# A change to a kernel

A Trainium2 kernel in raw Bass. Each change is traced through the code before it is run; then its result is given, and at the end why.

## The inputs

From the reference program:

~~~python
D_MODEL = 1024
BATCH = 1
SEQ = 512
DEPTH = 2
GRID_W = 64
CTX_LEN = 256
HEAD_DIM = 64
ATT_HEADS = (D_MODEL // 2) // HEAD_DIM
ATT_KV_HEADS = ATT_HEADS // 4
ATT_GROUP = ATT_HEADS // ATT_KV_HEADS
ATT_WIDTH = ATT_HEADS * HEAD_DIM
KV_WIDTH = ATT_KV_HEADS * HEAD_DIM
WINDOW = 128
BLOCK = 128
ROPE_BASE = 10000.0
RWKV_HEADS = (D_MODEL // 2) // HEAD_DIM
RWKV_WIDTH = RWKV_HEADS * HEAD_DIM
DECAY_LORA = 64
ICLR_LORA = 64
GATE_LORA = 128
MLP_HIDDEN = 4 * D_MODEL
N_EVEN = (DEPTH + 1) // 2
N_ODD = DEPTH // 2
NORM_EPS = 1e-6
GN_EPS = 64e-5
ATT_SPLITS = (ATT_WIDTH, KV_WIDTH, KV_WIDTH)
RWKV_SPLITS = (RWKV_WIDTH, RWKV_WIDTH, RWKV_WIDTH, DECAY_LORA, DECAY_LORA, ICLR_LORA, ICLR_LORA, GATE_LORA)
ATT_IN_WIDTH = ATT_WIDTH + 2 * KV_WIDTH
RWKV_IN_WIDTH = 3 * RWKV_WIDTH + 2 * DECAY_LORA + 2 * ICLR_LORA + GATE_LORA
AB_IN_WIDTH = ATT_IN_WIDTH + RWKV_IN_WIDTH
MIX_WIDTH = ATT_WIDTH + RWKV_WIDTH
F32 = jnp.float32
_drawn_inputs = setup_inputs
def setup_inputs(seed: int = 0) -> dict:
    key = jax.random.key(seed)
    ks = jax.random.split(key, 26)
    D = D_MODEL
    def nrm(k, shape, s):
        return jax.random.normal(k, shape, F32) * s
    return {
        'x': nrm(ks[0], (BATCH, SEQ, D), 1.0),
        'c': nrm(ks[1], (BATCH, D), 1.0),
        'ctx': nrm(ks[2], (BATCH, CTX_LEN, D), 1.0),
        'c_ctx': nrm(ks[3], (D,), 1.0),
        'mod_w': nrm(ks[4], (DEPTH, D, 6 * D), 0.5 * D ** -0.5),
        'mod_b': nrm(ks[5], (DEPTH, 6 * D), 0.02),
        'norm_g': 1.0 + nrm(ks[6], (DEPTH, 4, D), 0.02),
        'mlp_w1': nrm(ks[7], (DEPTH, D, MLP_HIDDEN), D ** -0.5),
        'mlp_w2': nrm(ks[8], (DEPTH, MLP_HIDDEN, D), MLP_HIDDEN ** -0.5),
        'ab_w_in': nrm(ks[9], (N_EVEN, D, AB_IN_WIDTH), D ** -0.5),
        'ab_w_out': nrm(ks[10], (N_EVEN, MIX_WIDTH, D), MIX_WIDTH ** -0.5),
        'att_sink': nrm(ks[11], (N_EVEN, ATT_HEADS), 0.5),
        'rwkv_mu': jax.random.uniform(ks[12], (N_EVEN, RWKV_IN_WIDTH), F32, 0.0, 1.0),
        'rwkv_w0': nrm(ks[13], (N_EVEN, 2, RWKV_WIDTH), 0.5),
        'rwkv_w2': nrm(ks[14], (N_EVEN, 2, DECAY_LORA, RWKV_WIDTH), 0.5 * DECAY_LORA ** -0.5),
        'rwkv_a0': nrm(ks[15], (N_EVEN, 2, RWKV_WIDTH), 0.5),
        'rwkv_a2': nrm(ks[16], (N_EVEN, 2, ICLR_LORA, RWKV_WIDTH), 0.5 * ICLR_LORA ** -0.5),
        'rwkv_g2': nrm(ks[17], (N_EVEN, GATE_LORA, RWKV_WIDTH), GATE_LORA ** -0.5),
        'rwkv_kk': 0.85 + nrm(ks[18], (N_EVEN, RWKV_WIDTH), 0.05),
        'rwkv_ka': 1.0 + nrm(ks[19], (N_EVEN, RWKV_WIDTH), 0.05),
        'rwkv_rk': nrm(ks[20], (N_EVEN, RWKV_HEADS, HEAD_DIM), 0.1),
        'rwkv_ln_w': 1.0 + nrm(ks[21], (N_EVEN, RWKV_WIDTH), 0.02),
        'rwkv_ln_b': nrm(ks[22], (N_EVEN, RWKV_WIDTH), 0.02),
        'conv_w_in': nrm(ks[23], (N_ODD, D, 3 * D), D ** -0.5),
        'conv_w': nrm(ks[24], (N_ODD, 3, D), 3.0 ** -0.5),
        'conv_w_out': nrm(ks[25], (N_ODD, D, D), D ** -0.5),
    }
def setup_inputs(seed=0):
    import zlib
    import numpy as np
    out = dict(_drawn_inputs(seed))
    spreads = {}
    factors = {'norm_g': 2.715,
     'att_sink': 64.0,
     'rwkv_w2': 2.894,
     'rwkv_kk': 61.21,
     'rwkv_ka': 2.758,
     'rwkv_ln_w': 38.814,
     'rwkv_ln_b': 34.924}
    for name, (base, spread) in spreads.items():
        noise = np.random.default_rng([zlib.crc32(name.encode()), seed]).standard_normal(out[name].shape)
        drawn = base * np.exp(spread * noise) if base else spread * noise
        out[name] = __import__('jax').numpy.asarray(drawn.astype(out[name].dtype))
    for name, factor in factors.items():
        out[name] = (out[name] * factor).astype(out[name].dtype)
    return out
~~~

## The kernel

This version passes the check below. Parts that the changes do not touch are left out, as marked.

~~~python
_PRM = [("modb0", 48), ("modb1", 48), ("g00", 8), ("g01", 8), ("g02", 8), ("g03", 8), ("g10", 8), ("g11", 8),
        ("g12", 8), ("g13", 8), ("mu", 15), ("w0", 8), ("a0", 8), ("kk", 4), ("ka", 4), ("rk", 4), ("lnw", 4),
        ("lnb", 4), ("cw", 24), ("sink", 8), ("c", 16)]
_CST = [("ident", 128), ("ones", 128), ("onesh", 128), ("scan", 768), ("upper", 64), ("upper_eq", 64), ("lower", 64),
        ("lvl1", 64), ("lvl1t", 64), ("eye64", 64), ("lvl", 5 * 64)]
_CSA = [("rot", 128), ("sel", 512), ("cos", 512), ("sin", 512), ("band_lo", 128), ("band_hi", 128)]
def _columns(table):
    at, out = 0, {}
    for name, n in table:
        out[name] = (at, n)
        at += n
    return out, at
# ... lines 13 to 39 left out
def build(nc, A):
# ... lines 41 to 45 left out
    MUL, ADD, SUB, MAX, MIN = ALU.mult, ALU.add, ALU.subtract, ALU.max, ALU.min
    P = 128
    T = A["x"].shape[2]
    C = A["ctx"].shape[2]
# ... lines 50 to 56 left out
    Q = 64
    G = 2 * N // P
    GD = N // P
# ... lines 60 to 71 left out
    def sb(stack, name, shape, dt=F32):
        return stack.enter_context(nc.sbuf_tensor(own(name), shape, dt))
    def sems(stack, *names):
        return [stack.enter_context(nc.semaphore(own(n))) for n in names]
# ... lines 76 to 92 left out
    psum = [top.enter_context(nc.psum_tensor(f"bank{i}", [P, 1024], F32)) for i in range(4)]
    def bank(i, lo=0, hi=512):
        return psum[i // 2][:, (i % 2) * 512 + lo:(i % 2) * 512 + hi]
# ... lines 96 to 120 left out
    def keep_warm(n, out, width=512):
        for _ in range(n):
            nc.tensor.matmul(out[:, 0:width], K("ones"), cst[:, 0:width], start=True, stop=True)
# ... lines 124 to 131 left out
    def act_hi(act, n, W, up=0):
# ... lines 133 to 135 left out
        nc.scalar.activation(W[0][n % 2][:], raw[n % 2][:], ACT.Copy).then_inc(hi_ready[n % 2], 1)
# ... lines 137 to 177 left out
    both = ((lambda s, m: 2 * (2 * s + m), (C, N)), (lambda s, m: 2 * (2 * s + m) + 1, (0, C)))
    with ExitStack() as st:
# ... lines 180 to 183 left out
        S = sems(st, "const_in", "x_in", "csig", "cs_ready", "eps_ready", "mod_ready", "sq_ready", "sq_used",
                 "ssum_done", "root_ready", "row_copied", "col_done", "hf_ready", "hs_ready", "hhi_ready", "h_even",
                 "h_odd", "dve_chain")
# ... lines 187 to 190 left out
        with nc.Block() as block:
# ... lines 192 to 202 left out
            def _(act):
# ... lines 204 to 219 left out
                for i in range(S_IN // 2):
                    for s in range(2):
                        act.wait_ge(mod_used[s], i + 1)
                    nc.scalar.activation(rows[:, 512 * i:512 * (i + 1)], bank(4 + i)[0:2], ACT.Copy)\
                        .then_inc(row_copied, 1)
                act.wait_ge(mod_ready, 1)
                for k in range(KT):
# ... lines 227 to 233 left out
                    if odd:
                        i.then_inc(hs_ready, 1)
                        act.wait_ge(hs_ready, k // 2 + 1)
                        i = nc.scalar.activation(hT[0][:, k], hf[k % 4], ACT.Copy)
# ... lines 238 to 240 left out
            def _(pe):
                def modulation(n):
                    pe.wait_ge(raw_loaded[n % 2], 16 * (n // 2 + 1))
                    at = (n % 2) * 256
                    for k in range(KT):
                        last = nc.tensor.matmul(bank(4 + n // 2, at, at + 256)[0:2], cs[:, k, :], raw[n % 2][:, k, :],
# ... lines 247 to 264 left out
                keep_warm(6, bank(6))
# ... lines 266 to 268 left out
            def _(dve):
# ... lines 270 to 279 left out
                link(nc.vector.tensor_tensor(mod0[:], bank(1, 0, 32).rearrange("p (m c) -> p m c", c=2),
                                             R("modb0", 0, 16).unsqueeze(2).to_broadcast([P, 16, 2]), ADD))
                dve.sem_inc(mod_ready, 1)
                for c in range(2):
                    link(nc.vector.scalar_tensor_tensor(nsc[:, c, :], mod0[:, 8:16, c], 1.0, R("g00"), ADD, MUL))
# ... lines 285 to 292 left out
                for k in range(0, KT, 2):
# ... lines 294 to 297 left out
                    for c, lo, hi in streams:
                        i = nc.vector.scalar_tensor_tensor(hT[1][:, k, lo:hi], hf[k % 4][:, lo:hi],
                                                           mod0[:, k, c:c + 1], hT[0][:, k, lo:hi].bitcast(F32), ADD,
# ... lines 301 to 311 left out
    with ExitStack() as st:
# ... lines 313 to 315 left out
        S = sems(st, "later_in", "mus_ready", "pad_ready", "pad_used", "mixed", "dve_chain")
# ... lines 317 to 321 left out
        def acc(n, m, lo, hi):
            t = psum[2 * (n % 2) + m]
            return t[:, 512 + lo:512 + hi] if lo < C else t[:, lo - C:hi - C]
        with clear_then_block(S) as block:
# ... lines 326 to 352 left out
            def _(act):
                for n in range(S_IN, S_MOD):
                    for m in range(2):
# ... lines 356 to 362 left out
                        if t < 6:
                            for lo, hi in segs:
                                i = nc.scalar.activation(d[:, lo - first:hi - first], acc(n, m, lo, hi), ACT.Copy)
                        else:
# ... lines 367 to 371 left out
                            for lo, hi in segs:
                                o = 1 + 2 * (lo > 0)
                                i = nc.scalar.activation(pad[j % 2][:, o + lo:o + hi], acc(n, m, lo, hi), ACT.Copy)
                            i.then_inc(pad_ready, 1)
                            for lo, hi in segs:
                                i = nc.scalar.activation(d[:, lo - first:hi - first], acc(n, m, lo, hi), ACT.Copy,
# ... lines 378 to 385 left out
            def _(dve):
# ... lines 387 to 390 left out
                link(nc.vector.tensor_scalar(mus[:, 0, :], R("mu"), -1.0, 1.0, MUL, ADD))
                dve.sem_inc(mus_ready, 1)
                for j in range(15):
# ... lines 394 to 400 left out
                    link(nc.vector.tensor_tensor(nb[:, a:N + 2], pad[j % 2][:, a:N + 2],
                                                 pad[j % 2][:, a + 2:N + 4], ADD))
                    dve.sem_inc(pad_used, 1)
                    dve.wait_ge(tile_free[n % 2][m], nth(n))
                    for lo, hi in segs:
                        o = 2 * (lo > 0)
                        i = nc.vector.scalar_tensor_tensor(d[:, lo - first:hi - first], nb[:, o + lo:o + hi],
                                                           mus[:, 1, j:j + 1], d[:, lo - first:hi - first], MUL, ADD)
# ... lines 409 to 412 left out
    with ExitStack() as st:
        sq = [sb(st, f"ksq{i}", [P, N]) for i in range(2)]
        S = sems(st, "ksq_ready", "knorm_sum", "knorm_used", "vt_done", "dve_chain")
        ksq_ready, knorm_sum, knorm_used, vt_done, dve_chain = S
        with clear_then_block(S) as block:
            @block.tensor
            def _(pe):
                for g in range(GD):
                    last = nc.tensor.transpose(psum[3][:, g * P:(g + 1) * P], kvT[:, 1, g * P:(g + 1) * P], K("ident"))
                last.then_inc(vt_done, 1)
                for p in range(PAIRS):
# ... lines 424 to 426 left out
                    for lo, hi in ((0, 512), (512, N)):
                        last = nc.tensor.matmul(psum[1 + p % 2][:, lo:hi], K("onesh"), sq[p % 2][:, lo:hi],
# ... lines 429 to 431 left out
            def _(act):
                for p in range(PAIRS):
                    act.wait_ge(knorm_sum, p + 1)
                    nc.scalar.activation(nrm[:, p, :], psum[1 + p % 2][:, 0:N], ACT.Sqrt).then_inc(knorm_used, 1)
                act.wait_ge(vt_done, 1)
                nc.scalar.activation(vtok[:].rearrange("p g c -> p (g c)"), psum[3][:, 0:N], ACT.Copy)
# ... lines 438 to 450 left out
    with ExitStack() as st:
# ... lines 452 to 461 left out
        S = sems(st, "sel_ready", "kd_done", "q_done", "kd_ready", "q_ready", "vs_ready", "s_done", "banded",
                 "max_ready", "exp_ready", "pt_done", "pt_ready", "o_done", "o_ready", "ot_done", "inv_ready",
             "dve_chain")
# ... lines 465 to 467 left out
        NU = len(units)
        SLICE = PAIRS * N // (2 * NU)
# ... lines 470 to 478 left out
        with nc.Fori(0, 2) as kv:
            with clear_then_block(S) as block:
                @block.scalar
                def _(act):
                    nc.scalar.activation(selS[:].rearrange("p a c -> p (a c)"),
                                         csa[:, bass.ds(csa_at["sel"][0] + kv * 256, 256)], ACT.Copy)\
                        .then_inc(sel_ready, 1)
                    nc.scalar.activation(vS[:], vtok[:, :, bass.ds(kv * HD, HD)], ACT.Copy).then_inc(vs_ready, 1)
                    act.wait_ge(kd_done, 1)
                    nc.scalar.activation(kd[:, 0:C], psum[0][:, 0:C], ACT.Copy).then_inc(sel_ready, 1)
                    def exponentials(u):
# ... lines 490 to 496 left out
                        nc.scalar.activation(pr[u % 2][:, 0:width(u)], psum[u % 2][:, 0:width(u)], ACT.Exp,
# ... lines 498 to 501 left out
                    def transposed(u):
# ... lines 503 to 506 left out
                        i = nc.scalar.activation(pt[u % 2][:, 0:min(n, 4) * P], bank(4 + u % 2, 0, min(n, 4) * P),
                                                 ACT.Copy)
                        if n == 5:
                            i = nc.scalar.activation(pt[u % 2][:, 4 * P:5 * P], transposed_at(u, 4), ACT.Copy)
# ... lines 511 to 517 left out
                def _(pool):
                    for u in range(NU):
                        pool.wait_ge(inv_ready, u + 1)
                        at = bass.ds(kv * (NU * SLICE) + u * SLICE, SLICE)
                        nc.gpsimd.tensor_tensor(kk_flat[:, at], kk_flat[:, at], nrm_flat[:, at], MUL)
                @block.tensor
                def _(pe):
                    pe.wait_ge(sel_ready, 1)
                    for lo, hi in ((0, C), (C, 512), (512, N)):
                        nc.tensor.matmul(psum[0][:, lo:hi], selS[:, 0, :], kvT[:, 0, lo:hi], start=True, stop=True)
                    for a, lo, hi in ((0, C, 512), (256, 512, N)):
                        last = nc.tensor.matmul(psum[1][:, a:a + hi - lo], selS[:, 1, :], kvT[:, 0, lo:hi],
# ... lines 530 to 535 left out
                    keep_warm(6, bank(6))
                    def scores(u):
                        i, b, h = units[u]
                        r = slice(h * HD, (h + 1) * HD)
# ... lines 540 to 543 left out
                        t = psum[u % 2]
                        nc.tensor.matmul(t[:, 0:C], lhs, kd[r, 0:C], start=True, stop=True)
                        at = C + js[0] * P
                        n0 = min(len(js) * P, 512 - C)
                        last = nc.tensor.matmul(t[:, C:C + n0], lhs, kd[r, at:at + n0], start=True, stop=True)
                        if len(js) == 3:
                            last = nc.tensor.matmul(t[:, 512:512 + P], lhs, kd[r, at + n0:at + n0 + P], start=True,
# ... lines 551 to 566 left out
                    keep_warm(4, bank(6))
                    for u in range(NU):
                        if u in (1, 2):
                            keep_warm(2, bank(7))
# ... lines 571 to 595 left out
                def _(dve):
# ... lines 597 to 603 left out
                    nc.vector.tensor_tensor(tmp[0][:], psum[0][:, C:N], KA("cos"), MUL)
                    link(nc.vector.tensor_tensor(tmp[1][:], psum[1][:, 0:T], KA("sin"), MUL))
                    link(nc.vector.tensor_tensor(kd[:, C:N], tmp[0][:], tmp[1][:], ADD))
                    dve.sem_inc(kd_ready, 1)
                    for i in range(2):
# ... lines 609 to 611 left out
                        link(nc.vector.tensor_tensor(qs[i][:], tmp[0][:], tmp[1][:], ADD))
                        dve.sem_inc(q_ready, 1)
                    bands = [1]
                    def maximum(u):
                        i, b, h = units[u]
                        e, t = u % 4, psum[u % 2]
                        dve.wait_ge(s_done, u + 1)
                        for c, j in enumerate(keys(b)):
                            if j != b:
                                a = C + c * P
                                nc.vector.tensor_tensor(t[:, a:a + P], t[:, a:a + P],
                                                        KA("band_lo" if j < b else "band_hi"), ADD)\
# ... lines 624 to 626 left out
                        link(nc.vector.reduce_max(mx[:, e:e + 1], t[:, 0:width(u)], AX.X))
# ... lines 628 to 630 left out
                    def denominator(u):
                        e = u % 4
                        dve.wait_ge(exp_ready, 2 * u + 2)
                        link(nc.vector.tensor_tensor(den[:, e:e + 1], rs[:, e:e + 1], es[:, e:e + 1], ADD))
# ... lines 635 to 657 left out
    ND = N // Q
    TURNS = (S_OUT - S_MOD) // PAIRS // 2
    WARM = 192
    LVL = 5
# ... lines 662 to 672 left out
    with nc.Fori(0, PAIRS) as p:
        with ExitStack() as st:
# ... lines 675 to 682 left out
            with clear_then_block(S) as block:
                @block.tensor
                def _(pe):
                    pe.wait_ge(lw_in, 1)
                    for kind in range(2):
                        for d in range(2):
                            r = slice(d * HD, (d + 1) * HD)
                            for lo, hi in ((0, 512), (512, N)):
                                last = nc.tensor.matmul(psum[2 * kind + d][:, lo:hi], lws[r, kind, :],
# ... lines 692 to 695 left out
                    keep_warm(5, bank(7))
                    pe.wait_ge(bsum_in, 1)
                    nc.tensor.matmul(bank(0), K("onesh"), bb[:, 0, 0:T], start=True, stop=True).then_inc(bsum_done, 1)
                    keep_warm(2, bank(7))
                @block.scalar
                def _(act):
                    nc.scalar.activation(lws[:], lw[:, p], ACT.Copy).then_inc(lw_in, 1)
                    for kind, (dst, bias) in enumerate(((sg, "w0"), (al, "a0"))):
                        for d in range(2):
                            act.wait_ge(lora_done, 2 * kind + d + 1)
                            nc.scalar.activation(dst[:, d, :], psum[2 * kind + d][:, 0:N], ACT.Sigmoid,
# ... lines 707 to 711 left out
                    nc.scalar.activation(rS[:], rT[:, p, :], ACT.Copy)
                    nc.scalar.activation(kkS[:], kkT[:, p, :], ACT.Copy).then_inc(own_ready, 1)
                    act.wait_ge(exc_ready, 1)
                    nc.scalar.activation(Pv[:], sg[:], ACT.Exp, scale=-DECAY).then_inc(exp_ready, 1)
                    nc.scalar.activation(vs[:, 0, :], vT[:, p, :], ACT.Copy).then_inc(vs_ready, 1)
                    act.wait_ge(vs_ready, 1)
                    nc.scalar.activation(vs[:, 1, 0:C], vs[:, 0, 0:C][:, ::-1], ACT.Copy)
                    nc.scalar.activation(vs[:, 1, C:N], vs[:, 0, C:N][:, ::-1], ACT.Copy).then_inc(vs_ready, 1)
# ... lines 720 to 728 left out
                def _(dve):
                    link = Chain(dve, dve_chain)
                    dve.wait_ge(sig_ready, 2)
                    nc.vector.tensor_tensor_scan(cum[:, 0, :], K("scan"), sg[:, 0, :], 0.0, MUL, ADD)
                    nc.vector.tensor_tensor_scan(cum[:, 1, :][:, ::-1], K("scan"), sg[:, 1, :][:, ::-1], 0.0, MUL,
                                                 ADD).then_inc(cum_ready, 1)
                    ka = prm[:, bass.ds(prm_at["ka"][0] + p, 1)]
                    link(nc.vector.tensor_scalar(oka[:], ka, -1.0, 1.0, MUL, ADD))
                    dve.wait_ge(sig_ready, 4)
                    link(nc.vector.tensor_scalar(kp[:], al[:], ka, oka[:], MUL, ADD))
# ... lines 739 to 758 left out
                    link(nc.vector.tensor_tensor(bb[:, 1, 0:T], kp[:, 0, C:N], kp[:, 1, C:N], ADD))
# ... lines 760 to 771 left out
        with ExitStack() as st:
            att_, btt, ktt, vtt = (sb(st, n, [P, G, P]) for n in ("at_tok", "b_tok", "k_tok", "v_tok"))
            LT, X, XT, W1, MT = (sb(st, n, [P, 2 * G, Q]) for n in ("LT", "X", "XT", "W1", "MT"))
# ... lines 775 to 777 left out
            F, E, GP, U = LT, X, MT, W1
            S = sems(st, "t_done", "t_ready", "pk_done", "lt_done", "l_done", "rb_done", "pk_used", "lt_used",
                     "l_used", "rb_used", "x0_ready", "x0t_done", "xt0_ready", "x_ready", "xt_ready", "tr_done",
                     "w_done", "w_ready", "xx_done", "me_done", "me_ready", "fg_done", "fg_ready",
                     "u_done", "u_ready", "zp_done", "z_ready", "y_done", "dve_chain", "mprod_ready",
                     "mod_done")
            (t_done, t_ready, pk_done, lt_done, l_done, rb_done, pk_used, lt_used, l_used, rb_used, x0_ready, x0t_done,
             xt0_ready, x_ready, xt_ready, tr_done, w_done, w_ready,
             xx_done, me_done, me_ready, fg_done, fg_ready, u_done, u_ready, zp_done, z_ready, y_done, dve_chain,
             mprod_ready, mod_done) = S
            msum = [t[:].rearrange("p d n -> p (d n)") for t in (kt, vs)]
            NBT = 3
            def half(i):
                return slice(i * Q, (i + 1) * Q)
# ... lines 792 to 802 left out
            def cols(i, b):
                return bank(i).rearrange("p (k j) -> p k j", j=Q)
# ... lines 805 to 808 left out
            def by_head(t, k0, k1):
                return t[:, k0:k1, :].rearrange("p (g h) j -> p h g j", h=2)
            with clear_then_block(S) as block:
# ... lines 812 to 819 left out
                def _(pe):
                    def transposes(src, b, out):
                        for g in range(4 * b, 4 * b + 4):
                            at = (g - 4 * b) * P
                            i = nc.tensor.transpose(out[:, at:at + P],
                                                    src[:, 2 * g:2 * g + 2, :].rearrange("p k j -> p (k j)"),
                                                    K("ident"))
                        return i
                    def first_transposes(b):
                        pe.wait_ge(x0_ready, b + 1)
                        if b:
                            pe.wait_ge(xt0_ready, b)
                        transposes(X, b, bank(5)).then_inc(x0t_done, 1)
                    for b in range(NBT):
# ... lines 834 to 840 left out
                                       kt[:, g // GD, (g % GD) * P:(g % GD + 1) * P],
                                       vs[:, g // GD, (g % GD) * P:(g % GD + 1) * P])[i]
                                last = nc.tensor.transpose(bank(i, (g - 4 * b) * P, (g - 4 * b + 1) * P), src,
                                                           K("ident"))
                        last.then_inc(t_done, 1)
                        if b:
                            pe.wait_ge(pk_used, b)
                        for g, h, c in units(b):
                            at = 512 * h + (g - 4 * b) * P
                            w = 2 if is_lat(g) else 1
                            t0 = (g % GD) * P + c * Q
                            last = nc.tensor.matmul(psum[3][half(c), at:at + w * Q], kt[half(h), g // GD, t0:t0 + Q],
                                                    AR[half(h), g, 0:w, half(c)], start=True, stop=True)
                        last.then_inc(pk_done, 1)
                        if b:
                            pe.wait_ge(lt_used, b)
                        keep_warm(1, bank(4), WARM)
                        for g, c, h in by_rows(b):
                            t0, at = (g % GD) * P + c * Q, (2 * (g - 4 * b) + c) * Q
                            last = nc.tensor.matmul(bank(4, at, at + Q)[half(h)], bt[half(h), g // GD, t0:t0 + Q],
                                                    AR[half(h), g, 0, half(c)], start=True, stop=True)
                        last.then_inc(lt_done, 1)
                        pe.wait_ge(t_ready, b + 1)
                        keep_warm(1, bank(2), WARM)
                        for g, c, h in by_rows(b):
                            if is_lat(g):
                                t0, at = (g % GD) * P + c * Q, (g - 4 * b) * Q
                                last = nc.tensor.matmul(bank(2 + h, at, at + Q)[half(c)],
                                                        bt[half(h), g // GD, t0:t0 + Q], AR[half(h), g, 1, half(c)],
                                                        start=True, stop=True)
                        last.then_inc(rb_done, 1)
                        for g, c, h in by_rows(b):
                            t0, at = (g % GD) * P + c * Q, (2 * (g - 4 * b) + c) * Q
                            last = nc.tensor.matmul(bank(0, at, at + Q)[half(h)], AR[half(h), g, 0, half(c)],
                                                    bt[half(h), g // GD, t0:t0 + Q], start=True, stop=True)
                        last.then_inc(l_done, 1)
                        if b:
                            first_transposes(b - 1)
                        keep_warm(1, bank(1))
# ... lines 880 to 888 stand in the diff
                                pe.wait_ge(x_ready, NBT * (lv - 1) + b + 1)
                            else:
                                pe.wait_ge(*((l_used, NBT), (rb_used, NBT), (xt0_ready, NBT))[b])
                                if b:
                                    keep_warm(2, bank(2 * b))
                            for g, c, h in by_rows(b):
                                n, at = 2 * g + c, (g - 4 * b) * Q
# ... lines 896 to 919 stand in the diff
                        for g, h, c in units(b):
                            k = 2 * g + h
                            nc.tensor.matmul(bank(2 * b, (k - 8 * b) * Q, (k - 8 * b + 1) * Q)[half(c)],
                                             MT[half(c), k, :], vtt[half(c), g, h * Q:(h + 1) * Q], start=True,
                                             stop=True)
                        keep_warm(1, bank(2 * b + 1), WARM)
                        for g, h, c in units(b):
                            k, n = 2 * g + h, 2 * g + c
                            last = nc.tensor.matmul(by_chunk(n, b)[half(h)],
                                                    att_[half(c), g, h * Q:(h + 1) * Q], XT[half(c), k, :],
                                                    start=True, stop=True)
                        last.then_inc(me_done, 1)
                    for b in range(NBT):
                        pe.wait_ge(me_ready, b + 1)
                        keep_warm(1, bank(2 * b), 256)
                        for g, h, c in units(b):
                            k = 2 * g + h
                            nc.tensor.matmul(bank(2 * b, (k - 8 * b) * Q, (k - 8 * b + 1) * Q)[half(c)],
                                             XT[half(c), k, :], F[half(c), k, :], start=True, stop=True)
                        if b == 0:
                            pe.wait_ge(me_ready, NBT)
                        if b == 2:
                            pe.wait_ge(fg_ready, 1)
                        keep_warm(1, bank(2 * b + 1), WARM)
                        for g, h, c in units(b):
                            n = 2 * g + c
                            last = nc.tensor.matmul(by_chunk(n, b)[half(h)],
                                                    ktt[half(c), g, h * Q:(h + 1) * Q],
                                                    vtt[half(c), g, h * Q:(h + 1) * Q], start=True, stop=True)
                        last.then_inc(fg_done, 1)
                    pe.wait_ge(fg_ready, NBT - 1)
                    keep_warm(2, bank(2))
                    pe.wait_ge(fg_ready, NBT)
                    def state_out(s):
                        for d in range(2):
                            n, at = ND * d + s, (s - C // Q) * Q
                            for h in range(2):
                                nc.tensor.matmul(bank(2 + d, at, at + Q)[half(h)], Z[half(h), d, s, :],
                                                 AR[half(h), n // 2, 1, half(n % 2)], start=True, stop=True)
                    def own_out(s):
                        for d in range(2):
                            n = ND * d + s
                            g, c = n // 2, n % 2
                            at = (4 * d + (s - C // Q) // 2) * Q
                            for h in range(2):
                                o = bank(4 + c, at, at + Q)[half(h)]
                                nc.tensor.matmul(o, U[half(c), 2 * g + h, :], RBT[half(c), lat(2 * g + h), :],
                                                 start=True, stop=False)
                                last = nc.tensor.matmul(o, vtt[half(c), g, h * Q:(h + 1) * Q],
                                                        RKT[half(c), lat(2 * g + h), :], start=False, stop=True)
                        return last
                    for s in range(ND):
                        pe.wait_ge(z_ready, s + 1)
                        for d in range(2):
                            n = ND * d + s
                            for h in range(2):
                                at = (2 * (s % 2) + d) * Q
                                last = nc.tensor.matmul(bank(6 + h, at, at + Q)[half(n % 2)], E[half(h), n, :],
                                                        Z[half(h), d, s, :], start=True, stop=True)
                        last.then_inc(u_done, 1)
                        keep_warm(1, bank((s + 1) % 2), 256)
                        if s >= C // Q:
                            state_out(s)
                        pe.wait_ge(u_ready, s + 1)
                        for d in range(2):
                            n = ND * d + s
                            g, c = n // 2, n % 2
                            for h in range(2):
                                last = nc.tensor.matmul(bank(s % 2, d * Q, (d + 1) * Q)[half(h)],
                                                        btt[half(c), g, h * Q:(h + 1) * Q], U[half(c), 2 * g + h, :],
                                                        start=True, stop=True)
                        last.then_inc(zp_done, 1)
                        keep_warm(1, bank((s + 1) % 2), 256)
                        if s >= C // Q:
                            last = own_out(s)
                    last.then_inc(y_done, 1)
                    for s in range(2):
                        pe.wait_ge(mod_used[s], TURNS * p + (S_IN // 2 + TURNS))
                    pe.wait_ge(z_ready, ND + 1)
                    for t in range(TURNS):
                        for s in range(2):
                            for m in range(2):
                                at = 4 * t + 2 * s + m
                                last = nc.tensor.matmul(bank(0, at, at + 1),
                                                        msum[s][:, 256 * t + m * P:256 * t + (m + 1) * P],
                                                        K("ones", 0, 1), start=True, stop=True)
                    last.then_inc(mod_done, 1)
                    keep_warm(4, bank(1))
                @block.scalar
                def _(act):
                    def first_xt(b):
                        act.wait_ge(x0t_done, b + 1)
                        nc.scalar.activation(XT[:, 8 * b:8 * b + 8, :], cols(5, b), ACT.Copy).then_inc(xt0_ready, 1)
                    for b in range(NBT):
                        act.wait_ge(t_done, b + 1)
                        for i, dst in enumerate((att_, btt, ktt, vtt)):
                            j = nc.scalar.activation(dst[:, 4 * b:4 * b + 4, :],
                                                     bank(i).rearrange("p (g c) -> p g c", c=P), ACT.Copy)
                        j.then_inc(t_ready, 1)
# ... lines 1019 to 1029 stand in the diff
                        for c in range(2):
                            i = nc.scalar.activation(of_chunks(E, b)[:, :, c, :],
                                                     chunk_bank(b, c).rearrange("p (g j) -> p g j", j=Q), ACT.Copy)
                        i.then_inc(me_ready, 1)
                @block.gpsimd
                def _(pool):
                    pool.wait_ge(pk_done, NBT)
                    with pool.Fori(0, TURNS) as t:
                        for s in range(2):
                            n = S_MOD + s
                            r = raw[n % 2]
                            pool.wait_ge(raw_loaded[n % 2], 16 * TURNS * p + 16 * t + 16 * (n // 2 + 1))
                            nc.gpsimd.tensor_tensor(r[:], r[:], cs[:, :, 0].unsqueeze(2).to_broadcast([P, KT, 256]),
                                                    MUL).then_inc(mprod_ready, 1)
                            for i, w in enumerate((4, 2)):
                                pool.wait_ge(mprod_ready, 6 * t + (3 * s + i + 1))
                                nc.gpsimd.tensor_tensor(r[:, 0:w, :], r[:, 0:w, :], r[:, w:2 * w, :], ADD)\
                                    .then_inc(mprod_ready, 1)
                            pool.wait_ge(mprod_ready, 6 * t + (3 * s + 3))
                            nc.gpsimd.tensor_tensor(msum[s][:, bass.ds(256 * t, 256)], r[:, 0, :], r[:, 1, :], ADD)\
                                .then_inc(mod_used[n % 2], 1)
                @block.vector
                def _(dve):
                    link = Chain(dve, dve_chain)
                    def wide(name, n, lo=0, hi=None):
                        return K(name, lo, hi).unsqueeze(1).to_broadcast([P, n, Q])
                    def wide2(name, n):
                        return K(name).unsqueeze(1).unsqueeze(1).to_broadcast([P, 2, n, Q])
                    nc.vector.memset(Z[:, :, 0, :], 0.0)
                    for b in range(NBT):
                        k0, k1 = lat_blocks(b)
                        g0, g1 = k0 // 2 - 4 * b, k1 // 2 - 4 * b
                        k = slice(8 * b, 8 * b + 8)
                        pp = psum[3][:, :].rearrange("p (h g j) -> p h g j", h=2, j=P)
                        dve.wait_ge(pk_done, b + 1)
                        nc.vector.tensor_tensor(by_head(RKT, lat(k0), lat(k1 - 1) + 1), pp[:, :, g0:g1, Q:P],
                                                wide2("upper_eq", g1 - g0), MUL)
                        nc.vector.tensor_tensor(by_head(MT, 8 * b, 8 * b + 8), pp[:, :, :, 0:Q], wide2("upper", 4),
                                                MUL).then_inc(pk_used, 1)
                        dve.wait_ge(lt_done, b + 1)
                        nc.vector.tensor_tensor(LT[:, k, :], cols(4, b), wide("upper", 8), MUL).then_inc(lt_used, 1)
                        dve.wait_ge(rb_done, b + 1)
                        rb = psum[1][:, :].rearrange("p (h w) -> p h w", h=2)[:, :, g0 * Q:g1 * Q]\
                            .rearrange("p h (g j) -> p h g j", j=Q)
                        nc.vector.tensor_tensor(by_head(RBT, lat(k0), lat(k1 - 1) + 1), rb,
                                                wide2("upper_eq", g1 - g0), MUL).then_inc(rb_used, 1)
                        dve.wait_ge(l_done, b + 1)
                        link(nc.vector.tensor_tensor(X[:, k, :], cols(0, b), wide("lvl1", 8), MUL))
                        dve.sem_inc(l_used, 1)
                        nc.vector.tensor_tensor(X[:, k, :], X[:, k, :], wide("eye64", 8), ADD).then_inc(x0_ready, 1)
                    for lv in range(LVL):
                        for b in range(NBT):
                            dve.wait_ge(w_done, NBT * lv + b + 1)
                            ww = psum[b][:, :].rearrange("p (h w) -> p h w", h=2)[:, :, 0:4 * Q]\
                                .rearrange("p h (g j) -> p h g j", j=Q)
# ... lines 1085 to 1096 stand in the diff
                        nc.vector.tensor_copy(F[:, k, :], cols(2 * b, b))
                        for c in range(2):
                            i = nc.vector.tensor_tensor(of_chunks(GP, b)[:, :, c, :],
                                                        chunk_bank(b, c).rearrange("p (g j) -> p g j", j=Q),
                                                        PC[:, k].rearrange("p (g c) -> p g c", c=2)[:, :, c]
                                                        .unsqueeze(2).to_broadcast([P, 4, Q]), MUL)
                        i.then_inc(fg_ready, 1)
                    dve.wait_ge(fg_ready, NBT)
                    dve.sem_inc(z_ready, 1)
                    for s in range(ND):
                        for d in range(2):
                            n = ND * d + s
                            i = nc.vector.scalar_tensor_tensor(Z[:, d, s + 1, :], Z[:, d, s, :], PC[:, n:n + 1],
                                                               GP[:, n, :], MUL, ADD)
                        link(i)
                        dve.wait_ge(u_done, s + 1)
                        c = s % 2
                        uf = [t[half(c), :, :].rearrange("p (d g h) v -> p d g h v", d=2, h=2)[:, :, s // 2, :, :]
                              for t in (U, F)]
                        up_ = psum[3][half(c), :].rearrange("p (h w) -> p h w", h=2)[:, :, 2 * Q * c:2 * Q * c + 2 * Q]
                        nc.vector.tensor_tensor(uf[0], up_.rearrange("p h (d v) -> p d h v", d=2), uf[1], ADD)\
                            .then_inc(u_ready, 1)
                        dve.wait_ge(zp_done, s + 1)
                        for d in range(2):
                            n = ND * d + s
                            i = nc.vector.scalar_tensor_tensor(Z[:, d, s + 1, :], bank(c, d * Q, (d + 1) * Q),
                                                               PC[:, n:n + 1], Z[:, d, s + 1, :], MUL, ADD)
                        i.then_inc(z_ready, 1)
                        dve.wait_ge(z_ready, s + 2)
                    dve.wait_ge(y_done, 1)
                    own_ = psum[2][:, :].rearrange("p (c d s j) -> p d s c j", c=2, d=2, j=Q)
                    for d in range(2):
                        y = yS[:] if d == 0 else yS[:][:, ::-1]
                        if d == 0:
                            link(nc.vector.tensor_copy(y, bank(2)))
                        else:
                            link(nc.vector.tensor_tensor(y, bank(3), y, ADD))
                        y4 = y.rearrange("p (s c j) -> p s c j", c=2, j=Q)
                        link(nc.vector.tensor_tensor(y4, own_[:, d], y4, ADD))
                    nc.vector.tensor_copy(rT[:, p, :], yS[:])
                    dve.wait_ge(mod_done, 1)
                    nc.vector.tensor_tensor(mod[:, bass.ds(4 * TURNS * p + 16, 4 * TURNS)], bank(0, 0, 4 * TURNS),
                                            prm[:, bass.ds(4 * TURNS * p + 16, 4 * TURNS)], ADD)
# ... lines 1140 to 1144 left out
    with ExitStack() as st:
# ... lines 1146 to 1148 left out
        S = sems(st, "g2_in", "mean_done", "yc_ready", "gsq_ready", "var_done", "root_ready", "yn_ready", "ys_ready",
                 "gate_done", "o_ready", "hi_made", "dve_chain", "lo_made")
        (g2_in, mean_done, yc_ready, gsq_ready, var_done, root_ready, yn_ready, ys_ready, gate_done, o_ready, hi_made,
         dve_chain, lo_made) = S
        with clear_then_block(S) as block:
# ... lines 1154 to 1173 left out
            def _(act):
# ... lines 1175 to 1184 left out
                nc.scalar.activation(h[0][:, 0:PAIRS, :], attT, ACT.Copy).then_inc(hi_made, 1)
# ... lines 1186 to 1190 left out
                for i in range(PAIRS):
                    act.wait_ge(o_ready, i + 1)
                    nc.scalar.activation(h[0][:, PAIRS + i, :], rT[:, i, :], ACT.Copy).then_inc(hi_made, 1)
            @block.vector
            def _(dve):
                link = Chain(dve, dve_chain)
                for i in range(PAIRS):
                    dve.wait_ge(mean_done, i + 1)
                    nc.vector.scalar_tensor_tensor(rT[:, i, :], bank(i), -1.0 / HD, rT[:, i, :], MUL, ADD)\
# ... lines 1200 to 1204 left out
                for i in range(PAIRS):
                    dve.wait_ge(ys_ready, i + 1)
                    link(nc.vector.tensor_tensor(rT[:, i, :], rT[:, i, :], vT[:, i, C:N], ADD))
# ... lines 1208 to 1220 left out
    class SquareSum:
# ... lines 1222 to 1225 left out
        def add(self, dve, t):
# ... lines 1227 to 1229 left out
            if t:
                nc.vector.tensor_tensor(self.acc[:], self.acc[:], self.sq[:], ADD).then_inc(self.ready, 1)
# ... lines 1232 to 1235 left out
    def dense(n0, nb, evac, W, h, squares=None, beside=None):
        with nc.Block() as block:
# ... lines 1238 to 1270 left out
            def _(act):
                for j in range(nb):
                    n = n0 + j
                    for m in range(2):
# ... lines 1275 to 1277 left out
                        nc.scalar.activation(evac(2 * j + m), bank(2 * (n % 2) + m), ACT.Copy)\
                            .then_inc(tile_free[n % 2][m], 1)
    def norms(layer, g_post, gate_tile, g_pre=None, pre_layer=None, pre_tile=None, n0=None):
        with ExitStack() as st:
# ... lines 1282 to 1288 left out
            x_ready, h_ready = (x_even, x_odd), (h_even, h_odd)
# ... lines 1290 to 1293 left out
            with clear_then_block(S) as block:
# ... lines 1295 to 1300 left out
                def _(act):
                    for r in range(rounds):
                        if r:
                            for k in range(KT):
                                act.wait_ge(x_ready[k % 2], k // 2 + 1)
# ... lines 1306 to 1311 left out
                    if rounds == 1:
                        for k in range(KT):
                            act.wait_ge(x_ready[k % 2], k // 2 + 1)
# ... lines 1315 to 1317 left out
                    for k in range(KT):
                        act.wait_ge(hf_ready, k + 1)
                        f = hf[k % 4][:]
                        if k % 2:
                            nc.scalar.activation(f, f, ACT.Identity, bias=shift(k), scale=1.0).then_inc(hs_ready, 1)
                            act.wait_ge(hs_ready, k // 2 + 1)
                            i = nc.scalar.activation(h[0][:, k], f, ACT.Copy)
# ... lines 1325 to 1327 left out
                if rounds == 2:
                    @block.tensor
                    def _(pe):
                        keep_warm(6, bank(5))
# ... lines 1332 to 1335 left out
                        keep_warm(5, bank(5))
                        pe_block(pe, n0, W, h, parts=one, ready=lambda k: (h_ready[k % 2], k // 2 + 1))
                @block.vector
                def _(dve):
# ... lines 1340 to 1344 left out
                    if g_pre:
                        link(nc.vector.scalar_tensor_tensor(nsc[:, 3, :], mod[:, pre_at + KT:pre_at + 2 * KT],
                                                            1.0, R(g_pre), ADD, MUL))
                    dve.wait_ge(root_ready, 1)
                    link(nc.vector.reciprocal(rst[0][:], rst[0][:]))
                    for k0 in range(0, KT, 2):
# ... lines 1351 to 1354 left out
                        nc.vector.tensor_tensor(x[:, k0, :], x[:, k0, :], yb[:, k0, :], ADD).then_inc(x_even, 1)
# ... lines 1356 to 1368 left out
                    for k in range(0, KT, 2):
# ... lines 1370 to 1373 left out
                        nc.vector.scalar_tensor_tensor(h[1][:, k], hf[k % 4][:], shift(k), h[0][:, k].bitcast(F32),
                                                       ADD, SUB).then_inc(h_even, 1)
                @block.gpsimd
                def _(pool):
                    if rounds == 2:
                        pool_lo(pool, n0, W)
                    for k in range(1, KT, 2):
                        pool.wait_ge(t_ready, k + 1)
                        nc.gpsimd.tensor_tensor(x[:, k, :], x[:, k, :], yb[:, k, :], ADD).then_inc(x_odd, 1)
# ... lines 1383 to 1388 left out
    def mlp(n0, last_phase):
        with ExitStack() as st:
# ... lines 1391 to 1397 left out
            with clear_then_block(S) as block:
# ... lines 1399 to 1422 left out
                def _(act):
                    def quarter(up, ahead):
                        for j in range(8):
                            n = n0 + j
                            if j < 4:
                                for m in range(2):
# ... lines 1429 to 1435 left out
                                    nc.scalar.activation(hid[0][:, t], sq[t % 2][:], ACT.Copy).then_inc(hid_hi, 1)
# ... lines 1437 to 1443 left out
                def _(dve):
                    def quarter(up, first, last=False):
                        for j in range(8):
                            n = n0 + j
                            for m in range(2):
# ... lines 1449 to 1456 left out
                                else:
# ... lines 1458 to 1462 left out
                                    else:
                                        i = nc.vector.tensor_tensor(yb[:, c, :], o, yb[:, c, :], ADD)
# ... lines 1465 to 1483 left out
    with ExitStack() as st:
        gates = sb(st, "gates", [P, 2 * KT, T])
        u = sb(st, "u", [P, KT, T + 2])
        S = sems(st, "chi_ready", "clo_ready", "conv_chain")
        chi_ready, clo_ready, conv_chain = S
        conv = gates[:, KT:2 * KT, :]
        def convolution(dve):
# ... lines 1491 to 1493 left out
            for k in range(KT):
# ... lines 1495 to 1499 left out
                for tap in (0, 2):
                    link(nc.vector.scalar_tensor_tensor(c, u[:, k, tap:tap + T],
                                                        R("cw", tap * KT + k, tap * KT + k + 1), c, MUL, ADD))
# ... lines 1503 to 1506 left out
        with nc.Block() as block:
# ... lines 1508 to 1512 left out
            def _(pe):
                keep_warm(5, bank(6))
                pe_block(pe, S_COUT, W, h, parts=one, ready=lambda k: (clo_ready, k + 1))
            @block.scalar
            def _(act):
                for k in range(KT):
                    nc.scalar.activation(h[0][:, k], conv[:, k, :], ACT.Copy).then_inc(chi_ready, 1)
# ... lines 1520 to 1537 left out
def kernel(**inputs):
# ... lines 1539 to 1543 left out
    T, C, D = v["x"].shape[1], v["ctx"].shape[1], v["x"].shape[2]
# ... lines 1545 to 1573 left out
    at, n = _columns(_PRM)
# ... lines 1575 to 1592 left out
~~~

## The check

Each version is built for the chip and then run in the instruction-level simulator with its race detector on. The run must end, and the outputs must be finite and agree with the reference within bounds. A version can fail by a data race, a semaphore race, a deadlock, NaN or inf, wrong values, a read of memory that it has not written, or a refusal by the build. The simulator fills memory that was never written with NaN and refuses most reads of bytes that still belong to an earlier tile.

## Change 1, to the kernel above

~~~diff
--- before.py
+++ after.py
@@ -880,9 +880,12 @@
                     pe.wait_ge(pk_used, NBT)
                     keep_warm(5, bank(6))
                     first_transposes(NBT - 1)
-                    def next_x(lv, b):
-                        pe.wait_ge(xt_ready, NBT * lv + b + 1)
-                        transposes(XT, b, bank(2 * b + 1)).then_inc(tr_done, 1)
+                    def next_xt(lv, b):
+                        t = NBT * lv + b
+                        pe.wait_ge(x_ready, t + 1)
+                        if t >= 2:
+                            pe.wait_ge(xt_ready, t - 1)
+                        transposes(X, b, bank(6 + t % 2)).then_inc(tr_done, 1)
                     for lv in range(LVL):
                         for b in range(NBT):
                             if lv:
@@ -896,24 +899,24 @@
                                 last = nc.tensor.matmul(bank(2 * b + h, at, at + Q)[half(c)], LT[half(h), n, :],
                                                         X[half(h), n, :], start=True, stop=True)
                             last.then_inc(w_done, 1)
-                            keep_warm(1, bank(6), WARM)
+                            if lv:
+                                next_xt(lv - 1, b)
                         for b in range(NBT):
                             pe.wait_ge(w_ready, NBT * lv + b + 1)
+                            if lv:
+                                pe.wait_ge(xt_ready, NBT * (lv - 1) + b + 1)
                             for g, h, c in units(b):
-                                k = 2 * g + h
-                                last = nc.tensor.matmul(bank(2 * b, (k - 8 * b) * Q, (k - 8 * b + 1) * Q)[half(c)],
-                                                        W1[half(c), k, :], XT[half(c), k, :], start=True, stop=True)
+                                k, at = 2 * g + h, (g - 4 * b) * Q
+                                last = nc.tensor.matmul(bank(2 * b + c, at, at + Q)[half(h)], XT[half(c), k, :],
+                                                        W1[half(c), k, :], start=True, stop=True)
                             last.then_inc(xx_done, 1)
-                            keep_warm(1, bank(6), WARM)
-                            if b and lv < LVL - 1:
-                                next_x(lv, b - 1)
-                        if lv < LVL - 1:
-                            next_x(lv, NBT - 1)
+                    for b in range(NBT):
+                        next_xt(LVL - 1, b)
                     def by_chunk(n, b):
                         at = (n // 2 - 4 * b) * Q
                         return chunk_bank(b, n % 2)[:, at:at + Q]
                     for b in range(NBT):
-                        pe.wait_ge(xt_ready, NBT * (LVL - 1) + b + 1)
+                        pe.wait_ge(xt_ready, NBT * LVL if b == 0 else NBT * (LVL - 1) + b + 1)
                         if b == 2:
                             pe.wait_ge(me_ready, 1)
                         keep_warm(1, bank(2 * b), 256)
@@ -1019,11 +1022,13 @@
                         if b:
                             first_xt(b - 1)
                     first_xt(NBT - 1)
-                    for lv in range(LVL - 1):
+                    for lv in range(LVL):
                         for b in range(NBT):
-                            act.wait_ge(tr_done, NBT * lv + b + 1)
-                            nc.scalar.activation(X[:, 8 * b:8 * b + 8, :], cols(2 * b + 1, b), ACT.Copy)\
-                                .then_inc(x_ready, 1)
+                            t = NBT * lv + b
+                            act.wait_ge(tr_done, t + 1)
+                            act.wait_ge(xx_done, t + 1)
+                            nc.scalar.activation(XT[:, 8 * b:8 * b + 8, :], cols(6 + t % 2, b), ACT.Copy)\
+                                .then_inc(xt_ready, 1)
                     for b in range(NBT):
                         act.wait_ge(me_done, b + 1)
                         nc.scalar.activation(F[:, 8 * b:8 * b + 8, :], cols(2 * b, b), ACT.Copy)
@@ -1085,12 +1090,11 @@
                             m = K("lvl", lv * Q, (lv + 1) * Q).unsqueeze(1).unsqueeze(1).to_broadcast([P, 2, 4, Q])
                             nc.vector.tensor_tensor(by_head(W1, 8 * b, 8 * b + 8), ww, m, MUL).then_inc(w_ready, 1)
                         for b in range(NBT):
-                            k = slice(8 * b, 8 * b + 8)
-                            if lv == 0:
-                                dve.wait_ge(xt0_ready, b + 1)
                             dve.wait_ge(xx_done, NBT * lv + b + 1)
-                            nc.vector.tensor_tensor(XT[:, k, :], XT[:, k, :], cols(2 * b, b), ADD)\
-                                .then_inc(xt_ready, 1)
+                            xx = psum[b][:, :].rearrange("p (c w) -> p c w", c=2)[:, :, 0:4 * Q]\
+                                .rearrange("p c (g j) -> p c g j", j=Q)
+                            xb = by_head(X, 8 * b, 8 * b + 8)
+                            nc.vector.tensor_tensor(xb, xb, xx, ADD).then_inc(x_ready, 1)
                     for b in range(NBT):
                         k = slice(8 * b, 8 * b + 8)
                         dve.wait_ge(fg_done, b + 1)
~~~

### Trace

**Step 1. The hunks.**
- Hunk 1 (PE): `next_x` becomes `next_xt`. It transposes `X` into `bank(6 + t % 2)` and waits on `x_ready` and `xt_ready`.
- Hunk 2 (PE): `keep_warm(1, bank(6), WARM)` is dropped twice. `next_xt(lv - 1, b)` follows the W matmuls. The second matmul swaps operands and writes `bank(2 * b + c)[half(h)]` after a new `xt_ready` wait. Three final `next_xt(4, b)` are added, and the M/E stage waits for `xt_ready` 15 at b = 0.
- Hunk 3 (ACT): 15 trips instead of 12. It copies banks 6/7 into `XT`, waits on `tr_done` and `xx_done`, and increments `xt_ready`.
- Hunk 4 (DVE): accumulates into `X` from `psum[b]` and increments `x_ready`. The `xt0_ready` wait is removed.

**Step 2. Counts.** NBT = 3, LVL = 5, G = 12. `w_done`, `w_ready`, `xx_done` and `x_ready` each reach 15. `tr_done` gets 4·3 from the loop plus 3 final, 15. `xt_ready` gets 15 from ACT. The largest waits on `x_ready` and `xt_ready` are 15 each. Each of these semaphores is incremented only by compute instructions of a single engine, so no wait has two possible meanings.

**Step 3. Can the new waits form a cycle?** ACT trip t needs `tr_done` t+1 and `xx_done` t+1.
- lv = 0: W(0,0..2) and xx(0,0..2) need only `w_ready`. `xx_done` reaches 3, then `x_ready` 3.
- lv = 1: W(1,0) waits `x_ready` 1, and `next_xt(0,0)` has t = 0. At t = 2, `xt_ready` ≥ 1 needs ACT trip 0, which has `tr_done` 1 and `xx_done` 1, both already issued. xx(1,b) waits `xt_ready` b+1, and ACT trip b has all its inputs.
- lv = 3, b = 1: t = 7, waits `x_ready` 8 and `xt_ready` 6. Trip 5 needs `tr_done` 6 and `xx_done` 6, both from level 2 or earlier.
- Final calls: t = 12, 13, 14 wait `x_ready` 13, 14, 15 and `xt_ready` 11, 12, 13. Trip 12 needs `tr_done` 13, issued two calls before the t = 14 wait.

Every wait points at earlier PE work. No deadlock.

**Step 4. Banks 6 and 7.** Transpose t writes `bank(6 + t % 2)`, whose previous reader is ACT trip t−2. That trip raises `xt_ready` to t−1, matching `pe.wait_ge(xt_ready, t - 1)`. For t = 0 and 1 the earlier reader is DVE on `psum[3]` (`pp`), covered by `pe.wait_ge(pk_used, NBT)`. `keep_warm(5, bank(6))` is an earlier PE write, and the Trainium skill, "TensorE: Matmul & The Clock Gate", states that matmuls start and end in program order. While ACT reads bank 6 (t = 4), PE may write bank 7 (t = 5), a different bank. After the loop, `chunk_bank` has its definition left out. The wait for `xt_ready` 15 at b = 0 puts every ACT read of banks 6/7 ahead of the M/E stage, whichever bank it uses.

**Step 5. `XT`.** ACT trip t overwrites `XT[:, 8b:8b+8]`. Its last reader is xx(lv,b), and `act.wait_ge(xx_done, t + 1)` covers it. The next reader xx(lv+1,b) waits `xt_ready` 3·lv+b+1, which is t+1.

At lv = 0, xx(0,b) reads the `XT` of `first_xt(b)` with no new wait. The `else` branch at b = 2 has `pe.wait_ge(xt0_ready, NBT)`, which precedes all xx(0,·). The removed DVE wait guarded a DVE read of `XT` that no longer exists. Nothing is left open there.

**Step 6. `X` in place on DVE.** Update (lv,b) reads and writes `X[:, 8b:8b+8]` after `xx_done` 3·lv+b+1.
- PE readers are W(lv,b), `next_xt(lv-1,b)` and `first_transposes(b)`. All are issued before xx(lv,b), so they complete before that increment.
- The previous DVE write is the `eye64` add (`x0_ready`) or update (lv−1,b) (`x_ready`). PE waited on that value before work preceding xx(lv,b), so the order passes through semaphores.
- `F` aliases `LT` and `E` aliases `X`. ACT writes them after `me_done`, which follows the PE wait for `xt_ready` 15, hence all transposes of `X` and all DVE updates.

**Step 7. Banks 2b and 2b+1.**
- xx(lv,b) writes both banks after `w_ready` 3·lv+b+1, the DVE read `ww`.
- W(lv+1,b) writes them after `x_ready` 3·lv+b+1, now raised by the DVE read of `xx`.
- `keep_warm(1, bank(2 * b), 256)` follows `xt_ready` 15, which implies `x_ready` 15.
- `xx` reads columns 0:256 of each bank on 128 partitions. The matmuls write `at` = 0, 64, 128, 192 on both `half(h)`, so all of it is freshly written with `start=True`.
- One PSUM input, fp32 SBUF output, shape [128, 2, 4, 64] on both sides: legal.

**Step 8. Row tiles.** The Trainium skill, "PSUM — Partial Sum Buffer", warns that different row tiles must not write one bank at once. In xx the row tile is `half(c)` and the bank is 2b+c, so each row tile has its own bank. `lhsT` and `rhs` both start at partition 64c. Could transpose t overlap the next W matmuls in a bank? It uses bank 6 or 7 and W uses 0 to 5.

**Step 9. Layouts.** `X[half(h), n = 2g+c]` holds the matrix of unit (g,h,c). A 128×128 transpose of `X[:, 2g:2g+2, :]` maps partition (h,i), column (c,j) to partition (c,j), column (h,i). That is `XT[half(c), 2g+h]`, the same map as `first_transposes`/`first_xt`. `cols(i, b)` ignores b and gives eight 64-column blocks, index 2(g−4b)+h.

`xx` is "p c g j". `by_head(X, …)` splits the index as (g, 2) and moves the inner factor first, which for `X` is c. For b = 1, g = 5, h = 0, c = 1: bank 3, columns 64:128, partitions 0:64, added to `X[0:64, 11]`, and n = 2·5+1 = 11. They agree.

**Step 10. Values.** W = `LT`ᵀ·`X` = L·X, and W1 = mask ∘ (L·X).
- Old update: XT += W1ᵀ·XT, whose transpose is X += X·W1.
- New update: `lhsT` = XT gives X·W1, so X += X·W1.

The recurrence is identical. At level lv ≥ 1, `XT` is the transpose of `X` after update lv−1, since `next_xt(lv-1, b)` waits for that update. The final three calls give the M/E stage the level-4 `XT`. The transposes and copies are fp32, so only summation order can differ.

**Step 11. Neighbours.** Consecutive ACT copies write disjoint `XT` blocks. Consecutive DVE updates touch disjoint `X` blocks. The removed `keep_warm` calls carried no waits, and their removal frees bank 6 for the transposes. No buffers or semaphores are added.

**Step 12. Forecast.** No fault is found in the printed lines. The riskiest new access is ACT overwriting `XT` while the xx matmuls read it, closed by `act.wait_ge(xx_done, t + 1)`. Next is the reuse of banks 6/7, closed by `pe.wait_ge(xt_ready, t - 1)` and the wait for `NBT * LVL`. The version is expected to pass.

Verdict before the run: it passes the check (chance of passing: 88 in 100).

### Result

The version passed the check. It also gave the right result on a Trainium2 chip.

## Why change 1 passed

A near version failed with a data race:

~~~text
PsumBankConflict: PSUM bank conflict (core 0): DVE READ(bank0) and the earlier PE WRITE(bank0) both use PSUM bank 0, partitions 0-31, and nothing orders them: the earlier instruction is PE instruction #1765 and engine DVE is only synchronized with PE instructions through #1764.
Prior Instruction I-2908 :  PE Matmult out=[dt.float32@bank0_set+256:[[1024, 128], [1, 192]]] in=[dt.float32@cst_set:[[1856, 128], [1, 192]], dt.float32@cst_set+128:[[1856, 128], [1, 128]]] start_tensor_calc=True stop_tensor_calc=True tile_size=(128, 128) tile_position=(0, 0) 
[cut]
~~~

From that version to this one:

~~~diff
--- before.py
+++ after.py
@@ -911,8 +911,6 @@
                                                         W1[half(c), k, :], start=True, stop=True)
                             last.then_inc(xx_done, 1)
-                            keep_warm(1, bank(2 * b, 256, 512), WARM)
                     for b in range(NBT):
                         next_xt(LVL - 1, b)
-                        keep_warm(1, bank(2 * b), WARM)
                     def by_chunk(n, b):
                         at = (n // 2 - 4 * b) * Q
~~~

The weak point is PSUM banks 2b and 2b+1, which DVE now reads as `xx` after `dve.wait_ge(xx_done, NBT * lv + b + 1)`. That wait covers PE work only up to the matmul carrying `last.then_inc(xx_done, 1)`. The rule comes from the Trainium skill, "PSUM — Partial Sum Buffer": two engines on one bank and quadrant collide even at disjoint columns, and reads can return wrong data. The passing version puts no write to those banks behind that increment until `pe.wait_ge(x_ready, NBT * (lv - 1) + b + 1)`, or, after the last level, `xt_ready` 15, which implies `x_ready` 15.

The near version placed `keep_warm(1, bank(2 * b, 256, 512), WARM)` directly after the increment. The message fits: a PE write at bank0 offset 256, 192 columns (`WARM`), instruction #1765, while DVE is synchronized only through #1764. The DVE reader is likely the `xx` add at b = 0, which reads columns 0:256; the bytes differ but the bank is shared. The old `keep_warm` at that spot wrote `bank(6)`, which DVE did not read there. The second removed call, `keep_warm(1, bank(2 * b), WARM)`, follows `next_xt`'s `x_ready` wait, so it looks ordered; its removal alone is not run.

The trace in hindsight. Step 7 decided it: it tied each later PE write to banks 2b and 2b+1 to `w_ready`, `x_ready` or `xt_ready` 15, the ordering the near version broke. One line of step 3 is false as written: at lv = 0 the W matmuls do not wait on `w_ready` but on `l_used`, `rb_used` and `xt0_ready` in the `else` branch; these waits also point at earlier PE work, so its finding of no deadlock stands. Step 12 ranked the `XT` overwrite as riskiest, while the near version failed on bank 2b (bank 0). Steps 4, 7, 8 and 9 rested on left-out definitions (`chunk_bank`, `units`, `by_rows`); step 4 said so for `chunk_bank`, and steps 7 to 9 inferred the ranges of g, h and c without saying so. The correct chip result settles those layouts and the recurrence of step 10.

To carry over. When a warm-up matmul is added or moved after a `then_inc` that releases a PSUM reader, check which bank it writes: unused columns of the reader's bank still collide where the two share a quadrant, so it needs another bank or quadrant, a place before the `then_inc`, or a wait on the reader.
